# A change to a kernel

A Trainium2 kernel in Tile. Each change is traced through the code before it is run; then its result is given, and at the end why.

## The inputs

From the reference program:

~~~python
D_MODEL = 1024
BATCH = 1
SEQ = 512
DEPTH = 1
GRID_W = 64
CTX_LEN = 256
N_Q_HEADS = 8
N_KV_HEADS = 2
HEAD_DIM = 64
GROUP = N_Q_HEADS // N_KV_HEADS
ATTN_DIM = N_Q_HEADS * HEAD_DIM
KV_DIM = N_KV_HEADS * HEAD_DIM
CONV_DIM = D_MODEL - ATTN_DIM
MIX_DIM = ATTN_DIM + CONV_DIM
CONV_K = 3
OFF_K = ATTN_DIM
OFF_V = OFF_K + KV_DIM
OFF_B = OFF_V + KV_DIM
OFF_C = OFF_B + CONV_DIM
OFF_U = OFF_C + CONV_DIM
MIX_IN_DIM = OFF_U + CONV_DIM
D_FF = 2816
N_MOD = 9
ROPE_THETA = 10000.0
Q_BLOCK = 128
ATTN_SCALE = HEAD_DIM ** -0.5
EPS = 1e-6
CHUNK = 64
N_META = 16
DN_HEADS = 8
DN_DK = 128
DN_DV = 256
DN_CONV = 4
DN_QK = DN_HEADS * DN_DK
DN_V = DN_HEADS * DN_DV
SB_HEADS = 8
SB_DH = 128
SB_W = SB_HEADS * SB_DH
SB_BLOCK = 128
D_FF_2 = -(-8 * D_MODEL // (3 * 256)) * 256
PROJ_WIDTH = 2 * DN_QK + 2 * DN_V + 2 * DN_HEADS + 3 * SB_W + 2 * D_MODEL
RMS_EPS = 1e-6
L2_EPS = 1e-6
_drawn_inputs = setup_inputs
def setup_inputs(seed=0):
    out = dict(first_inputs(seed))
    for name, value in second_inputs(seed + 1).items():
        if name != "x":
            out[name + "_2"] = value
    return out
def setup_inputs(seed=0):
    import zlib
    import numpy as np
    out = dict(_drawn_inputs(seed))
    spreads = {}
    factors = {'norm_ffn1': 5.793,
     'q_norm': 8.0,
     'k_norm': 8.0,
     'attn_out_norm': 4.316,
     'conv_out_norm': 4.358,
     'norm_ffn2': 6.478,
     'norm_mix_gain_2': 4.062,
     'dn_out_norm_gain_2': 8.0,
     'sb_q_norm_gain_2': 27.492,
     'sb_k_norm_gain_2': 26.957,
     'norm_ffn_gain_2': 12.953}
    for name, (base, spread) in spreads.items():
        noise = np.random.default_rng([zlib.crc32(name.encode()), seed]).standard_normal(out[name].shape)
        drawn = base * np.exp(spread * noise) if base else spread * noise
        out[name] = __import__('jax').numpy.asarray(drawn.astype(out[name].dtype))
    for name, factor in factors.items():
        out[name] = (out[name] * factor).astype(out[name].dtype)
    return out
~~~

## The kernel

This version passes the check below. Parts that the changes do not touch are left out, as marked.

~~~python
from contextlib import ExitStack
import numpy as np
import concourse.bass as bass
import concourse.tile as tile
from concourse import mybir
F32 = mybir.dt.float32
F32R = mybir.dt.float32r
I32 = mybir.dt.int32
AF = mybir.ActivationFunctionType
ALU = mybir.AluOpType
AX = mybir.AxisListType
PSUM = bass.MemoryType.PSUM
P = 128
D = 1024
KD = 8
S = 512
C = 256
# ... lines 18 to 64 left out
    return np.ascontiguousarray(w.reshape(k // P, P, n // P, P).transpose(2, 1, 0, 3))
def prepare(inp):
    a = {k: np.asarray(v) for k, v in inp.items()}
    f = lambda v: v.reshape(-1, P).T
    cols = []
    for n, w in VEC:
        v = a[n]
        if n in ("q_norm", "k_norm"):
            v = np.concatenate([v[0], v[0]])[:, None]
        elif n in ("conv_w", "conv_q_2", "conv_k_2", "conv_v_2"):
            v = np.concatenate([f(v[0, j]) for j in range(v.shape[1])], axis=1)
        elif n in ("dn_a_log_2", "dn_dt_bias_2"):
            v = np.broadcast_to(v[0][None, :], (P, w))
        else:
            v = f(v)
        assert v.shape == (P, w), (n, v.shape)
        cols.append(v)
    eye, base, rope = consts()
    win = a["w_in_2"][0]
    d = {
        "xt": np.ascontiguousarray(a["x"][0].T.reshape(KD, P, S)),
        "ctxt": np.ascontiguousarray(a["ctx"][0].T.reshape(KD, P, C)),
        "metat": np.ascontiguousarray(a["meta_tokens_2"].T.reshape(KD, P, NM).transpose(1, 0, 2)),
        "vec": np.ascontiguousarray(np.concatenate(cols, axis=1)),
        "cst": base, "rope": rope, "eye": eye,
        "wada": np.ascontiguousarray(a["w_ada"][0]),
        "w1i": pack(a["w_ffn1_in"][0]), "w1o": pack(a["w_ffn1_out"][0]),
        "wmi": pack(a["w_mix_in"][0]), "wmo": pack(a["w_mix_out"][0]),
        "w2i": pack(a["w_ffn2_in"][0]), "w2o": pack(a["w_ffn2_out"][0]),
        "win": pack(np.concatenate([win[:, :6144], win[:, 6160:]], axis=1)),
        "wab": np.ascontiguousarray(win[:, 6144:6160].reshape(KD, P, 16).transpose(1, 0, 2)),
        "wbd": np.ascontiguousarray(a["w_branch_dn_2"][0].reshape(16, P, D)),
        "wbs": pack(a["w_branch_sb_2"][0]), "wo": pack(a["w_out_2"][0]),
        "w3i": pack(a["w_ffn_in_2"][0]), "w3o": pack(a["w_ffn_out_2"][0]),
    }
    return d
INS = ["xt", "ctxt", "metat", "vec", "cst", "rope", "eye", "wada", "w1i", "w1o", "wmi", "wmo", "w2i", "w2o",
       "win", "wab", "wbd", "wbs", "wo", "w3i", "w3o"]
class K:
    def __init__(self, tc, d, dbg=None):
        self.tc = tc
        self.nc = tc.nc
        self.d = d
        self.dbg = dbg or {}
        self.V, self.A, self.T = tc.nc.vector, tc.nc.scalar, tc.nc.tensor
    def dump(self, name, i, ap):
        if name in self.dbg:
            self.nc.sync.dma_start(self.dbg[name][i], ap)
    def vec(self, name, i=0, n=1):
        o, w = VOFF[name]
        return self.vect[:, o + i:o + i + n]
    def cs(self, name, n=P):
        o = CST.index(name) * P
        return self.cst[:, o:o + n]
    def csr(self, name):
        o = {"sl": 0, "ti": P}[name]
        return self.cstr[:, o:o + P]
    def tt(self, out, a, b, op):
        return self.V.tensor_tensor(out=out, in0=a, in1=b, op=op)
    def stt(self, out, a, s, b, op0, op1):
        return self.V.scalar_tensor_tensor(out=out, in0=a, scalar=s, in1=b, op0=op0, op1=op1)
    def ts(self, out, a, s1, op0, s2=None, op1=None):
        if op1 is None:
            return self.V.tensor_scalar(out=out, in0=a, scalar1=s1, scalar2=None, op0=op0)
        return self.V.tensor_scalar(out=out, in0=a, scalar1=s1, scalar2=s2, op0=op0, op1=op1)
    def act(self, out, a, func, bias=0.0, scale=1.0, **kw):
        return self.A.activation(out=out, in_=a, func=func, bias=bias, scale=scale, **kw)
    def split(self, h, l, src):
        self.act(h, src, AF.Copy)
        self.tt(l, src, h.bitcast(F32), ALU.subtract)
    def wload(self, ap, n, pre=None):
        raw = self.perm.tile([P, 1024], F32, name="raw", tag="raw", bufs=3)
        if pre is not None:
            pre(raw)
        else:
            dst = raw[:, :n]
            if len(ap.shape) == 3 and ap.shape[1] * ap.shape[2] == n:
                dst = dst.rearrange("p (a b) -> p a b", b=ap.shape[2])
            self.last_load = self.nc.sync.dma_start(dst, ap)
        wh = self.perm.tile([P, 1024], F32R, name="wh", tag="wh", bufs=self.NW)
# ... lines 145 to 155 stand in the diff
            jobs[i][1](loaded.pop(i))
            if bg:
                bg(i)
    def mm3(self, out, w, y, start, stop):
        outs = out if isinstance(out, list) else [out]
        ys = y if isinstance(y, list) else [y]
        for i, (a, b) in enumerate(((0, 0), (0, 1), (1, 0))):
            for o, yy in zip(outs, ys):
                self.T.matmul(o, lhsT=w[a], rhs=yy[b], start=start and i == 0, stop=stop and i == 2)
    def gemm(self, outs, ws, nk, ys, k0=0, start=True, stop=True):
        for k in range(nk):
            wh, wl = ws[k // 8]
            c = (k % 8) * P
            self.mm3(outs, (wh[:, c:c + P], wl[:, c:c + P]), ys(k0 + k), start and k == 0, stop and k == nk - 1)
    def open_mm(self, bufs=2):
        self.es_mm.close()
        self.mmb = bufs
        self.pmm = self.es_mm.enter_context(self.tc.tile_pool(name="pmm", bufs=1, space=PSUM))
    def mmtile(self):
        return self.pmm.tile([P, 1024], F32, name="mm", tag="mm", bufs=self.mmb)
    def rsqrt(self, out, v, a):
        self.act(a, v, AF.Ln)
        self.act(out, a, AF.Exp, scale=-0.5)
        self.act(a, out, AF.Square)
        self.stt(v, v, -0.5, a, ALU.mult, ALU.mult)
        self.stt(out, v, 1.5, out, ALU.add, ALU.mult)
    def rsqrt_small(self, out, v, a, b):
        self.ts(a.bitcast(I32), v.bitcast(I32), 1, ALU.logical_shift_right)
        self.ts(out.bitcast(I32), a.bitcast(I32), -1.0, ALU.mult, float(0x5F3759DF), ALU.add)
        for _ in range(3):
            self.tt(a, out, out, ALU.mult)
            self.stt(b, v, -0.5, a, ALU.mult, ALU.mult)
            self.stt(out, b, 1.5, out, ALU.add, ALU.mult)
    def pin(self, after):
        with self.tc.issue_after(after.ins):
            return self.A.preload_act_table_set(NEXP)
    def sq_add(self, f, src, lo, hi, pool, scale=1.0):
        if f == 0:
            self.act(self.acc[:, lo:hi], src, AF.Square, scale=scale)
        else:
            q = pool.tile([P, hi - lo], F32, name="sq", tag=f"sq{hi - lo}", bufs=2)
            self.act(q, src, AF.Square, scale=scale)
            self.tt(self.acc[:, lo:hi], self.acc[:, lo:hi], q, ALU.add)
    def r_from_acc(self, r, spans, pool, bank, n=D):
        v = pool.tile([P, 770], F32, name="rv", tag="tg", bufs=1 if pool.name == "m1" else 2)
        a = pool.tile([P, 770], F32, name="ra", tag="tu", bufs=2)
        for i, (ca, cr, k) in enumerate(spans):
            ps = bank()
            self.T.matmul(ps[:, :k], lhsT=self.cs("ones"), rhs=self.acc[:, ca:ca + k], start=True, stop=True)
            self.ts(v[:, cr:cr + k], ps[:, :k], 1.0 / n, ALU.mult, EPS, ALU.add)
            o = slice(cr, cr + k)
            self.rsqrt(r[:, o], v[:, o], a[:, o])
    def make_y(self, k, src, gain, dh, dl):
        self.act(dh, src, AF.Copy, scale=gain)
        self.stt(dl, src, gain, dh.bitcast(F32), ALU.mult, ALU.subtract)
    def ffn(self, kind, w_in, w_out, groups, pool, fin, bg=None, late=None):
        A_, n = kind == "A", (768 if kind == "A" else 512)
        r = self.r
        hid = {}
        gu = {}
        def ys(k):
            y, z = self.yh[k], self.yl[k]
            if kind == "A":
                return [(y[:, :512], z[:, :512]), (self.ych[k], self.ycl[k])]
            if kind == "B":
                return [(y[:, :256], z[:, :256]), (y[:, 256:514], z[:, 256:514])]
            return [(y[:, :512], z[:, :512])]
        def outs(ps):
            return {"A": [ps[:, :512], ps[:, 512:770]], "B": [ps[:, :256], ps[:, 512:770]], "C": [ps[:, :512]]}[kind]
        def scaled(ps, nm):
            t = pool.tile([P, 770], F32, name=nm, tag=nm, bufs=2)
            if kind == "A":
                self.tt(t, ps[:, :770], r, ALU.mult)
            elif kind == "B":
                v = lambda q: q.rearrange("p (a b) -> p a b", a=2)
                self.tt(v(t[:, :512]), v(ps)[:, :, :256], v(r[:, :512]), ALU.mult)
                self.V.tensor_copy(t[:, 512:514], ps[:, 768:770])
            else:
                self.tt(t[:, :512], ps[:, :512], r[:, :512], ALU.mult)
            return t
        parts = [(0, 0, 512, 512)] + ([(514, 512, 256, 513)] if A_ else [])
        def ys_main(k):
            y, z = self.yh[k], self.yl[k]
            return [(y[:, :512], z[:, :512]), (self.ych[k][:, 2:], self.ycl[k][:, 2:])]
        held = []
        def main(ws):
            ps = self.mmtile()
            self.gemm([ps[:, :512], ps[:, 514:770]], ws, KD, ys_main)
            held.append((ps, ws))
        def product(ws):
            if ws:
                ps = self.mmtile()
# ... lines 248 to 254 stand in the diff
                ps = product(ws)
                t = scaled(ps, "tg")
                for c, o, w, b in parts:
                    self.last_silu = self.act(t[:, c:c + w], t[:, c:c + w], AF.Silu, bias=0.0 if kind == "C" else t[:, b:b + 1])
                gu[f] = t
            return go
        def up(f, slot):
            def go(ws):
                ps = product(ws)
                t = scaled(ps, "tu")
                g = gu.pop(f)
                hh = pool.tile([P, n], F32R, name="hh", tag=f"hh{slot}")
                hl = pool.tile([P, n], F32R, name="hl", tag=f"hl{slot}")
                for c, o, w, b in parts:
                    if kind == "C":
                        self.tt(t[:, c:c + w], t[:, c:c + w], g[:, c:c + w], ALU.mult)
                    else:
                        self.stt(t[:, c:c + w], t[:, c:c + w], t[:, b:b + 1], g[:, c:c + w], ALU.add, ALU.mult)
                    self.split(hh[:, o:o + w], hl[:, o:o + w], t[:, c:c + w])
                hid[f] = (hh, hl)
            return go
        def out(grp, f, last):
            def go(ws):
                ps = self.mmtile()
                pieces = lambda k: [(hid[grp[k]][0][:, o:o + w], hid[grp[k]][1][:, o:o + w]) for _, o, w, _ in parts]
# ... lines 280 to 296 stand in the diff
        self.tt(dst, src, self.vec("b_ada", m * 8, 8), ALU.add)
    def ada_pe(self, m, pool, psum, own):
        ps = []
        def part(k):
            def go(ws):
                if k == 0:
                    ps.extend(psum.tile([P, 512], F32, name="ap", tag="b0", bufs=2) for _ in range(2))
                if own:
                    raw = self.perm.tile([P, 1024], F32, name="raw", tag="raw", bufs=3)
                    self.ada_dma(raw, m, k)
                    hs = []
                    for h in range(2):
                        i = 4 * (k % 2) + h
                        hs.append([pool.tile([P, 768], F32R, name=n, tag=n + str(i))[:, :512] for n in ("hh", "hl")])
                        self.split(*hs[h], raw[:, h * 512:(h + 1) * 512])
                else:
                    hs = [[w[:, h * 512:(h + 1) * 512] for w in ws[0]] for h in range(2)]
                for h in range(2):
                    for i in range(2):
                        self.T.matmul(ps[h][:4], lhsT=self.csr4[:, k, :], rhs=hs[h][i],
                                      start=k == 0 and i == 0, stop=k == KD - 1 and i == 1)
            return go
        def end(ws):
            row = pool.tile([P, 1024], F32, name="row", tag="araw", bufs=2)
            self.act(row[:4, :512], ps[0][:4], AF.Copy)
            self.V.tensor_copy(row[:4, 512:], ps[1][:4])
            tp = psum.tile([P, 512], F32, name="sb", tag="b1", bufs=2)
            t = tp[:, :32].rearrange("p (f c) -> p f c", c=4)
            for f in range(KD):
                self.T.transpose(t[:, f, :], row[:4, f * P:(f + 1) * P], self.cs("ident")[:4, :4])
            for i, dst in enumerate((self.mx, self.mc)):
                self.ada_out(m, dst[:, m, :], t[:, :, i])
                self.tt(dst[:, m, :], dst[:, m, :], t[:, :, 2 + i], ALU.add)
        w = lambda k: [] if own else [(self.d["wada"][k * P:(k + 1) * P, m * D:(m + 1) * D], 1024)]
        return [(w(k), part(k)) for k in range(KD)] + [([], end)]
    def ada_dve(self, m, pool, psum):
        n = 2 if m < 5 else 1
        acc = [pool.tile([P, 1024], F32, name="aacc", tag=f"aacc{i}", bufs=1) for i in range(n)]
        for k in range(KD):
            raw = pool.tile([P, 1024], F32, name="araw", tag="araw", bufs=2)
            self.ada_dma(raw, m, k)
            for i in range(n):
                c = self.csil[:, k, i:i + 1]
                if k == 0:
                    self.ts(acc[i], raw, c, ALU.mult)
                else:
                    self.stt(acc[i], raw, c, acc[i], ALU.mult, ALU.add)
            yield
        for i in range(n):
            dst = (self.mx, self.mc)[i]
            t = pool.tile([P, 1024], F32, name="atr", tag="araw", bufs=2)
            self.V.transpose(t, acc[i])
            rd = pool.tile([P, 32], F32, name="ard", tag="ard", bufs=2)
            self.V.tensor_reduce(out=rd, in_=t.rearrange("p (b j) -> p b j", j=32), axis=AX.X, op=ALU.add)
            ps = psum.tile([P, 512], F32, name="aps", tag="b0", bufs=2)
            self.T.matmul(ps[:, :32], lhsT=self.sel, rhs=rd, start=True, stop=True)
            for q in range(4):
                sl = slice(32 * q, 32 * q + 32)
                self.tt(dst[sl, m, :], ps[sl, :32].rearrange("p (t q) -> p t q", q=4)[:, :, q],
                        self.vec("b_ada", m * 8, 8)[sl], ALU.add)
            yield
    def ffn1(self):
        tc, nc = self.tc, self.nc
        with ExitStack() as es:
            pool = es.enter_context(tc.tile_pool(name="f1", bufs=1, side="left", reuse_waits="tile"))
            psum = es.enter_context(tc.tile_pool(name="pf1", bufs=1, space=PSUM))
            self.ctx = [pool.tile([P, C], F32, name="ctx", tag=f"ctx{k}") for k in range(KD)]
            cs = pool.tile([P, 16], F32, name="cs")
            nc.sync.dma_start(self.vect, self.d["vec"])
            nc.sync.dma_start(self.cst[:, :P], self.d["cst"][:, :P])
            self.csil = pool.tile([P, 8, 2], F32, name="csil")
            cc = self.vec("c", 0, 16)
            self.pre = self.pin(self.act(cs, cc, AF.Silu))
            self.V.tensor_copy(self.csil, cs.rearrange("p (c k) -> p k c", c=2))
            self.csr4 = pool.tile([P, 8, 4], F32R, name="csr4")
            self.split(self.csr4[:, :, :2], self.csr4[:, :, 2:], self.csil)
            self.run(self.ada_pe(1, pool, psum, False), ahead=2)
            with tc.issue_after(self.last_load.ins):
                nc.sync.dma_start(self.cst[:, P:], self.d["cst"][:, P:NPERM])
                for k in range(KD):
                    nc.sync.dma_start(self.x[k], self.d["xt"][k])
                    nc.sync.dma_start(self.ctx[k], self.d["ctxt"][k])
                self.sel = pool.tile([P, P], F32, name="sel")
                nc.sync.dma_start(self.sel, self.d["cst"][:, NPERM + P:])
            ga = pool.tile([P, 2, 8], F32, name="ga")
            self.stt(ga[:, 0], self.mx[:, 1, :], 1.0, self.vec("norm_ffn1", 0, 8), ALU.add, ALU.mult)
            self.stt(ga[:, 1], self.mc[:, 1, :], 1.0, self.vec("norm_ffn1", 0, 8), ALU.add, ALU.mult)
            for k in range(KD):
                self.make_y(k, self.x[k], ga[:, 0, k:k + 1], self.yh[k][:, :512], self.yl[k][:, :512])
                self.make_y(k, self.ctx[k], ga[:, 1, k:k + 1], self.ych[k][:, 2:], self.ycl[k][:, 2:])
            def norms(ws):
                for k in range(KD):
                    self.sq_add(k, self.x[k], 0, 512, pool)
# ... lines 390 to 401 stand in the diff
            def rest():
                for m in range(2, 9):
                    yield from self.ada_dve(m, pool, psum)
                    if m == 2:
                        self.ts(g2[:, 0], self.mx[:, 2, :], 0.5, ALU.mult)
                        self.ts(g2[:, 1], self.mc[:, 2, :], 0.5, ALU.mult)
                    if m == 4:
                        for i, mm in enumerate((self.mx, self.mc)):
# ... lines 410 to 416 stand in the diff
                self.stt(self.ctx[f], ps[:, 512:768], g2[:, 1, f:f + 1], self.ctx[f], ALU.mult, ALU.add)
                if last:
                    self.dump("x1", f, self.x[f])
                    self.dump("c1", f, self.ctx[f])
                    self.make_y(f, self.x[f], g4[:, 0, f:f + 1], self.yh[f][:, :512], self.yl[f][:, :512])
                    self.make_y(f, self.ctx[f], g4[:, 1, f:f + 1], self.ych[f][:, 2:], self.ycl[f][:, 2:])
                    for i, m in ((0, self.mx), (1, self.mc)):
                        self.split(self.ych[f][:, i:i + 1], self.ycl[f][:, i:i + 1], m[:, 3, f:f + 1])
                        self.V.tensor_copy(self.yh[f][:, 512:514], self.ych[f][:, 0:2].bitcast(F32))
                        self.V.tensor_copy(self.yl[f][:, 512:514], self.ycl[f][:, 0:2].bitcast(F32))
                    self.sq_add(f, self.x[f], 0, 512, pool)
                    self.sq_add(f, self.ctx[f], 512, 768, pool)
            self.ffn("A", self.d["w1i"], self.d["w1o"], [list(range(0, 8)), list(range(8, 15)), list(range(15, 22))],
                     pool, fin, bg, late)
            for _ in gen:
                pass
    def mixer1(self, yc):
        tc, nc = self.tc, self.nc
        r = self.r
        W = self.d["wmi"]
        with ExitStack() as es:
            pool = es.enter_context(tc.tile_pool(name="m1", bufs=1, side="left", reuse_waits="tile"))
            es_p = es.enter_context(ExitStack())
            psum = es_p.enter_context(tc.tile_pool(name="pm1", bufs=1, space=PSUM))
            tg = "s"
            rope = pool.tile([P, 2 * S], F32, name="rope")
            nc.sync.dma_start(rope, self.d["rope"])
            cos, sin = rope[:, :S], rope[:, S:]
            blk = pool.tile([P, P], F32, name="blk")
            nc.sync.dma_start(blk, self.d["cst"][:, NPERM:NPERM + P])
            bank = lambda: psum.tile([P, 512], F32, name=tg, tag=tg, bufs=2)
            self.r_from_acc(r, [(0, 0, 512), (512, 514, 256)], pool, bank)
            nc.vector.memset(r[:, 512:514], 1.0)
            ksh = [pool.tile([P, S + C], F32R, name="ksh", tag=f"ksh{g}") for g in range(2)]
            ksl = [pool.tile([P, S + C], F32R, name="ksl", tag=f"ksl{g}") for g in range(2)]
            qs = [pool.tile([P, S], F32R, name="qs", tag=f"qs{h}") for h in range(8)]
            vs = pool.tile([P, 6, 2, P], F32R, name="vs")
            at = [pool.tile([P, S], F32, name="at", tag=f"at{j}") for j in range(4)]
            tv = pool.tile([P, 770], F32, name="tv")
            sct = [cos, sin, tv[:, :S], pool.tile([P, S], F32, name="sct")]
            v2 = lambda q: q.rearrange("p (a b) -> p a b", a=2)
            def ysA(k):
                return [(self.yh[k][:, :512], self.yl[k][:, :512]), (self.ych[k], self.ycl[k])]
            def ysB(k):
                y, z = self.yh[k], self.yl[k]
                return [(y[:, :256], z[:, :256]), (y[:, 256:514], z[:, 256:514])]
            def kv_in(ws):
                ps = self.mmtile()
                self.gemm([ps[:, :512], ps[:, 512:770]], ws, KD, ysA)
                t = pool.tile([P, 770], F32, name="tg", tag="tg", bufs=1)
                self.tt(t, ps[:, :770], r, ALU.mult)
                o = pool.tile([P, 768], F32, name="ko", tag="to", bufs=2)
                self.act(o[:, :512], t[:, :512], AF.Identity, bias=t[:, 512:513])
                self.act(o[:, 512:], t[:, 514:], AF.Identity, bias=t[:, 513:514])
                return o
            def x_in(ws, out):
                ps = self.mmtile()
                self.gemm([ps[:, :256], ps[:, 512:770]], ws, KD, ysB)
                t = pool.tile([P, 770], F32, name="tg", tag="tg", bufs=1)
                self.V.tensor_copy(t[:, 512:513], ps[:, 768:769])
                self.tt(v2(t[:, :512]), v2(ps)[:, :, :256], v2(r[:, :512]), ALU.mult)
                self.act(out, t[:, :512], AF.Identity, bias=t[:, 512:513])
            def head_norm(o, n, gain):
                q = pool.tile([P, 770], F32, name="tu", tag="tu", bufs=2)
                self.act(q[:, :n], o, AF.Square)
                v = tv
                for c in range(0, n, 512):
                    w = min(512, n - c)
                    ps = bank()
                    self.T.matmul(ps[:, :w], lhsT=blk, rhs=q[:, c:c + w], start=True, stop=True)
                    self.ts(v[:, c:c + w], ps[:, :w], 1.0 / 64, ALU.mult, EPS, ALU.add)
                a = pool.tile([P, 770], F32, name="tu", tag="tu", bufs=2)
                self.rsqrt(q[:, :n], v[:, :n], a[:, :n])
                self.stt(o, o, gain, q[:, :n], ALU.mult, ALU.mult)
            def apply_rope(o):
                q = pool.tile([P, 770], F32, name="tu", tag="tu", bufs=2)[:, :512]
                self.V.stream_shuffle(q, o, [i ^ 1 for i in range(32)])
                self.tt(q, q, sin, ALU.mult)
                self.tt(o, o, cos, ALU.mult)
                self.tt(o, o, q, ALU.add)
# ... lines 497 to 506 left out
            def job_v(ws):
                o = kv_in(ws)
                for c0, n in ((0, 4), (4, 2)):
                    ps = psum.tile([P, 512], F32, name="pt", tag="t", bufs=2)
# ... lines 511 to 513 left out
                    for g in range(2):
                        self.split(vs[:, c0:c0 + n, g, 0:64], vs[:, c0:c0 + n, g, 64:128], src[:, :, g, :])
# ... lines 516 to 527 left out
            jobs = [([(W[4], 1024)], job_k), ([(W[5], 1024)], job_v)]
            jobs += [([(W[j], 1024)], job_q(j)) for j in range(4)]
            self.run(jobs)
# ... lines 531 to 533 left out
            psum = es_p.enter_context(tc.tile_pool(name="pm2", bufs=1, space=PSUM))
            tg, ns2 = "t", 1
            p2 = es.enter_context(tc.tile_pool(name="m2", bufs=1, side="right", reuse_waits="tile"))
            def unit(h, half):
                g, e, j = h // 4, h % 2, h // 2
                pr = []
                for qt in range(2):
                    q0 = (half * 2 + qt) * P
                    lq = qs[h][:, q0:q0 + P]
                    sx = psum.tile([P, 1024], F32, name="sx", tag="s2", bufs=ns2)
# ... lines 544 to 547 left out
                    self.V.tensor_reduce(out=st[:, 0:1], in_=sx[:, :768], axis=AX.X, op=ALU.max)
# ... lines 549 to 551 left out
                    self.V.reciprocal(st[:, 6:7], st[:, 3:4])
# ... lines 553 to 556 left out
                for c in range(3):
                    ps = psum.tile([P, 512], F32, name="pt", tag="t", bufs=2)
# ... lines 559 to 564 left out
                    self.split(h_, l_, ps)
                    pp.append((h_, l_))
                yield
                ps = psum.tile([P, 512], F32, name="pt", tag="t", bufs=2)
# ... lines 569 to 591 left out
            def bg(i):
                for _ in range(5):
# ... lines 594 to 618 left out
            jobs = []
            for j in range(4):
                jobs += [([(W[10 + j], 1024)], job_in("cc", j)), ([(W[14 + j], 1024)], job_in("cu", j)),
                         ([(W[6 + j], 1024)], job_in("cb", j))]
            self.run(jobs, bg)
            def normed(src, gain, dst):
                rr = pool.tile([P, 770], F32, name="to", tag="to", bufs=2)
                self.r_from_acc(rr, [(0, 0, 512)], pool, bank, n=512)
                for j in range(4):
                    t = pool.tile([P, 770], F32, name="tu", tag="tu", bufs=2)[:, :512]
                    self.stt(t, src[j], self.vec(gain, j), rr[:, :512], ALU.mult, ALU.mult)
                    self.split(*dst[j], t)
                return dst
            g7 = pool.tile([P, 8], F32, name="g7")
            self.stt(g7, self.mx[:, 7, :], 1.0, self.vec("norm_ffn2", 0, 8), ALU.add, ALU.mult)
            def job_out(ops, f, last):
                def go(ws):
                    ps = self.mmtile()
                    self.gemm([ps[:, :512]], ws, 4, lambda k: [ops[k]])
# ... lines 638 to 641 left out
                    self.stt(self.x[f], t, self.mx[:, 5, f:f + 1], self.x[f], ALU.mult, ALU.add)
                    if last:
                        self.dump("x2", f, self.x[f])
                        self.make_y(f, self.x[f], g7[:, f:f + 1], self.yh[f][:, :512], self.yl[f][:, :512])
                        for i in range(2):
                            self.split(self.yh[f][:, 512 + i:513 + i], self.yl[f][:, 512 + i:513 + i], self.mx[:, 6, f:f + 1])
# ... lines 648 to 653 left out
            def finish(ws):
                for _ in gen:
                    pass
                self.r_from_acc(ra, [(512, 0, 512)], pool, bank, n=512)
            jobs = [([(wo[f, :, 4:8, :], 512)], job_out(co, f, False)) for f in range(KD)]
            jobs.insert(4, ([], finish))
            jobs += [([(wo[f, :, 0:4, :], 512)], job_out(ao, f, True)) for f in range(KD)]
            self.run(jobs, bg)
            self.r_from_acc(self.r, [(0, 0, 512)], pool, bank)
    def ffn2(self):
        tc, nc = self.tc, self.nc
        with ExitStack() as es:
# ... lines 666 to 670 left out
            self.ts(g8, self.mx[:, 8, :], 0.5, ALU.mult)
# ... lines 672 to 684 left out
            self.V.tensor_reduce(out=self.sm, in_=ms.rearrange("p k t -> p t k"), axis=AX.X, op=ALU.add)
    def mixer2(self, upto):
        tc, nc, d = self.tc, self.nc, self.d
        es = ExitStack()
        with es:
# ... lines 690 to 730 left out
            self.V.tensor_copy(R[:, :NM], r1[:, :NM])
# ... lines 732 to 740 left out
            def projT(ws, out, m=P, mm=self.mmtile):
                ps = mm()
                self.gemm([ps[:, :264], ps[:, 512:776]], ws, KD, ysT)
                self.tt(v2(out[:m]), v2(ps)[:m, :, :264], v2(R)[:m], ALU.mult)
            def projX(ws, out, mm=self.mmtile):
                ps = mm()
                self.gemm([ps[:, :512]], ws, KD, ysX)
# ... lines 748 to 752 left out
            def job_ab(ws):
# ... lines 754 to 761 left out
                self.V.tensor_copy(ab[:, :4], ps[:, :64].rearrange("p (c x) -> p c x", c=4))
                self.V.tensor_copy(ab[:16, 4], ps[:16, 64:80])
# ... lines 764 to 797 left out
            self.V.tensor_copy(col[:, :, :4], ps[:, :10].rearrange("p (a c) -> p a c", a=2)[:, :, :4])
            self.V.tensor_copy(col[:16, :, 4:], ps[:16, :10].rearrange("p (a c) -> p a c", a=2)[:, :, 4:])
# ... lines 800 to 802 left out
            def job_k(h):
                def go(ws):
                    ps = mT()
                    self.gemm([ps[:, :264], ps[:, 512:776]], ws, KD, ysT)
# ... lines 807 to 809 left out
                    self.split(v2(hh), v2(hl), src)
# ... lines 811 to 818 left out
                    self.V.tensor_copy(nk[:, 4:], col[:, 1, 4:])
# ... lines 820 to 824 left out
            def job_q(h):
                def go(ws):
                    ps = mX()
                    self.gemm([ps[:, :512]], ws, KD, ysX)
# ... lines 829 to 839 left out
                    self.split(hh, hl, t)
                    heads[h]["q"] = (hh, hl)
                return go
            def job_sv(h):
                def go(ws):
                    ps = mT()
                    self.gemm([ps[:, :264], ps[:, 512:776]], ws, KD, ysT)
# ... lines 847 to 853 left out
                    self.split(vh[:, :4], vl[:, :4], ps.rearrange("p (c x) -> p c x", c=4))
                    ps = q1.tile([P, 512], F32, name="z", tag="z", bufs=2)
                    self.T.transpose(ps[:16, :P], t[:, 512:], self.cs("ident"))
                    self.split(vh[:16, 4], vl[:16, 4], ps[:16, :P])
# ... lines 858 to 863 left out
            def sb_head(h):
# ... lines 865 to 871 left out
                def first(j):
# ... lines 873 to 885 left out
                    self.split(lkh, lkl, lk)
# ... lines 887 to 896 left out
                    wh = p1.tile([P, 512], F32R, name="wh", tag="wh", bufs=2)[:m, c0:]
# ... lines 898 to 911 left out
                self.split(osb[h][0], osb[h][1], pv)
# ... lines 913 to 919 left out
            jobs = [([(None, 1024, pre_ab)], job_ab)]
            for h in range(9):
                if h > 0:
                    jobs += [([], lambda ws, h=h: [None for _ in sb_head(h - 1)])]
                if h < 8:
                    heads[h] = {}
                    jobs += [([(Wn[56 + h], 1024)], job_k(h)), ([(Wn[48 + h], 1024)], job_q(h)),
                             ([(Wn[64 + h], 1024)], job_sv(h))]
                jobs += [job_g(h)] if h < 5 else [job_g(f) for f in range(5, 8)] if h == 8 else []
            self.run(jobs, ahead=2)
            es_1.close()
            self.open_mm()
            def job_bs(f):
                def go(ws):
# ... lines 934 to 937 left out
                    self.gemm([ps[:, :512]], ws, KD, lambda k: [osb[k]])
# ... lines 939 to 942 left out
            if upto <= 4:
                self.run(jobs_bs)
# ... lines 945 to 972 left out
            for f in range(KD):
                self.split(mgh[f], mgl[f], ms[f])
            def job_wo(f):
                def go(ws):
                    ps = self.mmtile()
                    self.gemm([ps[:, :512]], ws, KD, lambda k: [(mgh[k], mgl[k])])
# ... lines 979 to 983 left out
            self.run([([(d["wo"][f], 1024)], job_wo(f)) for f in range(KD)])
    def delta(self, es, eg, gl, kdl, beta, g5, bd, first, free, tail, last):
# ... lines 986 to 995 left out
        def tile_(tag, n, bufs=1, dt=F32):
# ... lines 997 to 1039 left out
        def prep(h):
# ... lines 1041 to 1130 left out
            self.V.tensor_copy(XQ[:68].rearrange("p (c i) -> p c i", i=32), X[:68].rearrange("p (i c) -> p c i", c=8))
# ... lines 1132 to 1238 left out
        def gated(h):
            s = st[h]
            og = []
            for half in range(2):
# ... lines 1243 to 1249 left out
                self.split(gh, gl_, z)
# ... lines 1251 to 1268 left out
        def step(gen):
            return ([], lambda ws: [None for _ in gen()])
# ... lines 1271 to 1279 left out
        jobs = kq(0) + [step(lambda: prep(0))] + vv(0) + first[:4] + [step(lambda: inverse(0)), step(lambda: scan(0))]
        jobs += first[4:] + [([], free_osb)]
        for h in range(1, 10):
            g, b = h - 1, h - 2
            bj = [([(w_b(b, i), 1024)], job_b(b, i)) for i in range(2)] if 0 <= b else []
            if h == 9:
                jobs += bj
                continue
            if h < 8:
                jobs += kq(h) + [step(lambda h=h: prep(h))]
            if g > 0:
                jobs += [step(lambda g=g: inverse(g))] + vv(g) + [step(lambda g=g: scan(g))]
            jobs += bj
            jobs += [([(Wn[32 + 2 * g + i], 1024)], job_z(g, i)) for i in range(2)]
            jobs += [([], lambda ws, g=g: gated(g))]
            if h == 8:
                jobs += tail
        self.run(jobs, ahead=2)
    def ffn3(self):
        tc, nc = self.tc, self.nc
        with ExitStack() as es:
            pool = es.enter_context(tc.tile_pool(name="f3", bufs=1, side="left", reuse_waits="tile"))
            psum = es.enter_context(tc.tile_pool(name="pf3", bufs=1, space=PSUM))
            self.r_from_acc(self.r, [(0, 0, 512)], pool, lambda: psum.tile([P, 512], F32, name="sb"))
# ... lines 1304 to 1308 left out
    def body(self, upto=9):
        tc, nc = self.tc, self.nc
        with ExitStack() as es:
            perm = self.perm = es.enter_context(tc.tile_pool(name="perm", bufs=1, side="left", reuse_waits="tile"))
# ... lines 1313 to 1321 left out
            self.mx = perm.tile([P, 9, 8], F32, name="mx")
            self.mc = perm.tile([P, 5, 8], F32, name="mc")
# ... lines 1324 to 1327 left out
            pyc = yc.enter_context(tc.tile_pool(name="yc", bufs=1, side="right", reuse_waits="tile"))
            self.ych = [pyc.tile([P, 2 + C], F32R, name=f"ych{k}", tag=f"ych{k}") for k in range(KD)]
            self.ycl = [pyc.tile([P, 2 + C], F32R, name=f"ycl{k}", tag=f"ycl{k}") for k in range(KD)]
# ... lines 1331 to 1333 left out
            pre = self.pin(self.last_silu)
            with tc.issue_after(pre.ins):
# ... lines 1336 to 1341 left out
            pre = self.pin(self.last_silu)
            with tc.issue_after(pre.ins):
# ... lines 1344 to 1359 left out
~~~

## The check

Each version is built for the chip and then run in the instruction-level simulator with its race detector on. The run must end, and the outputs must be finite and agree with the reference within bounds. A version can fail by a data race, a semaphore race, a deadlock, NaN or inf, wrong values, a read of memory that it has not written, or a refusal by the build. The simulator fills memory that was never written with NaN and refuses most reads of bytes that still belong to an earlier tile. Tile gives a tile its slot at its first write; tiles of one tag take their slots in the order in which the code first writes them, while other ready work may be reordered; a deadlock over slots is found when the kernel is built.

## Change 1, to the kernel above

~~~diff
--- before.py
+++ after.py
@@ -145,11 +145,13 @@
         wl = self.perm.tile([P, 1024], F32R, name="wl", tag="wl", bufs=self.NW)
         self.split(wh[:, :n], wl[:, :n], raw[:, :n])
         return wh, wl
-    def run(self, jobs, bg=None, ahead=1):
+    def run(self, jobs, bg=None, ahead=1, pre=()):
         loaded = {}
         def load(i):
             if i < len(jobs) and i not in loaded:
                 loaded[i] = [self.wload(*l) for l in jobs[i][0]]
+        for i in pre:
+            load(i)
         for i in range(len(jobs)):
             for j in range(i, i + ahead + 1):
                 load(j)
@@ -248,7 +250,7 @@
                 self.gemm(outs(ps), ws, KD, ys)
             else:
                 ps, ws = held.pop(0)
-                self.gemm([ps[:, 512:514]], ws, KD, lambda k: [(self.ych[k][:, :2], self.ycl[k][:, :2])])
+                self.gemm([ps[:, 512:514]], ws, KD, lambda k: [tuple(t[:, k, :] for t in self.shift)])
             return ps
         def gate(f):
             def go(ws):
@@ -280,17 +282,18 @@
                 self.gemm([ps[:, o:o + w] for _, o, w, _ in parts], ws, len(grp), pieces)
                 fin(f, ps, last)
             return go
-        jobs = []
+        jobs, pre = [], []
         for gi, grp in enumerate(groups):
             for i, f in enumerate(grp):
                 lg, lu = [(w_in[f], 1024)], [(w_in[NF + f], 1024)]
                 if late and f == 0:
-                    jobs += [(lg, main), (lu, main)] + late + [([], gate(f)), ([], up(f, i))]
+                    pre = [len(late), len(late) + 1]
+                    jobs += late + [(lg, main), (lu, main), ([], gate(f)), ([], up(f, i))]
                 else:
                     jobs += [(lg, gate(f)), (lu, up(f, i))]
             for f in range(KD):
                 jobs.append(([(w_out[f, :, grp[0]:grp[-1] + 1, :], len(grp) * P)], out(grp, f, gi == len(groups) - 1)))
-        self.run(jobs, bg)
+        self.run(jobs, bg, pre=pre)
     def ada_dma(self, raw, m, k):
         self.nc.sync.dma_start(raw, self.d["wada"][k * P:(k + 1) * P, m * D:(m + 1) * D])
     def ada_out(self, m, dst, src):
@@ -390,12 +393,15 @@
                     self.sq_add(k, self.ctx[k], 512, 768, pool)
                 self.r_from_acc(self.r, [(0, 0, 512), (512, 514, 256)], pool, lambda: psum.tile([P, 512], F32, name="sb", tag="b1", bufs=2))
             def shift(ws):
+                self.shift = [pool.tile([P, KD, 2], F32R, name=n) for n in ("shh", "shl")]
+                for i, m in ((0, self.mx), (1, self.mc)):
+                    self.split(*(t[:, :, i] for t in self.shift), m[:, 0, :])
                 for k in range(KD):
-                    for i, m in ((0, self.mx), (1, self.mc)):
-                        self.split(self.ych[k][:, i:i + 1], self.ycl[k][:, i:i + 1], m[:, 0, k:k + 1])
+                    for y, t in zip((self.ych, self.ycl), self.shift):
+                        self.V.tensor_copy(y[k][:, :2], t[:, k, :].bitcast(F32))
                 self.act(self.cstr[:, 0:P], self.cs("sl"), AF.Copy)
                 self.act(self.cstr[:, P:2 * P], self.cs("ti"), AF.Copy)
-            late = [([], norms)] + self.ada_pe(0, pool, psum, True) + [([], shift)]
+            late = self.ada_pe(0, pool, psum, True) + [([], norms), ([], shift)]
             nc.vector.memset(self.r[:, 512:514], 1.0)
             g2 = pool.tile([P, 2, 8], F32, name="g2")
             g4 = pool.tile([P, 2, 8], F32, name="g4")
@@ -410,7 +416,7 @@
                             self.stt(g4[:, i], mm[:, 4, :], 1.0, self.vec("norm_mix", 0, 8), ALU.add, ALU.mult)
             gen = rest()
             def bg(i):
-                if i > len(late):
+                if i > len(late) + 2:
                     next(gen, None)
             def fin(f, ps, last):
                 self.stt(self.x[f], ps[:, :512], g2[:, 0, f:f + 1], self.x[f], ALU.mult, ALU.add)
~~~

### Trace

1. Hunks in order.
 - `run` gains `pre=()` and calls `load(i)` for those indices before the loop. It touches tags `raw` (3 slots), `wh` and `wl` (`NW` slots).
 - `product`: the held branch takes its moving operand from `self.shift` instead of `ych/ycl[:, :2]`.
 - `ffn`: the `late` jobs move in front of the two `main` jobs, and `pre = [len(late), len(late) + 1]`.
 - `shift`: two new F32R tiles [P, 8, 2] in pool `f1`, two wide splits, then 16 `tensor_copy` into `ych/ycl[:, :2]`.
 - `late`: `norms` moves after `ada_pe(0)`. Tags `b0`, `b1`, `araw`, `sq*`, `tg`, `tu` are concerned.
 - `bg`: threshold `i > len(late)` becomes `i > len(late) + 2`.

2. Job indices. `ada_pe` returns KD parts plus `end`, 9 jobs; with `norms` and `shift`, `len(late)` is 11. `jobs` is empty when f = 0 of group 0 is reached, so parts are 0..7, `end` 8, `norms` 9, `shift` 10, main(lg) 11, main(lu) 12, gate(0) 13, up(0) 14. `pre` is [11, 12], the two weight jobs. Is f == 0 met again? The groups are 0..7, 8..14, 15..21, so only once.

3. `run` by hand. Before the loop `loaded` holds 11 and 12. At i = 0, `load(0)` and `load(1)` store empty lists. At i = 10, `load(11)` finds its key. At i = 11 neither 11 nor 12 is reloaded, and 11 is popped. At i = 12, key 12 is still present, `load(13)` stores an empty list, and 12 is popped. At i = 14, `load(15)` brings gate(1)'s weights. No popped index is asked for again, since j starts at i. Other callers pass no `pre`.

4. Could the early loads form a slot cycle? `raw` order is now lg, lu, then the eight own parts. The lg and lu raws are freed by their own `split`, which needs a `wh/wl` slot. Those slots were last held by `ada_pe(1)` weights, whose matmuls come earlier and wait on nothing from here. The own parts split into `hh0, hh1, hh4, hh5` and the `hl` twins, not `wh`. `NW` is in a left-out line, so the smallest useful value, 2, is tried: lg and lu fill both slots, and no wload comes until `load(15)` at i = 14. It needs lg's slot, whose last reader is gate(0)'s small product at i = 13, already written in the code. The lu slot is wanted by `load(16)` at i = 15, after up(0) at 14. No wait points forward.

5. PSUM slots. `mm` has 2 buffers of two banks; `b0` and `b1` have 2 banks each, 8 banks together. The mains now take their `mm` tiles at 11 and 12, after `late`, and release them after `scaled` at 13 and 14. gate(1) takes the third `mm` tile after that. On `b1` the order is `end`'s `sb`, then two for `norms`; each is drained by its own reader. `b0` holds the two `ap` tiles until `end` copies them to `row`. Nothing in `late` waits for an `mm` tile.

6. Accumulation bits. main writes `ps[:, :512]` (first bank) and `ps[:, 514:770]` (second bank). The held product writes `ps[:, 512:514]` in the second bank with start at k = 0. The Trainium skill's PSUM page says that `first_mm` clears bits over the bank's written quadrants, not data. The 514:770 group ends at k = 7 before the small group begins, so its sums stay. Is that order now weaker, since `shift` no longer stands between? Both groups are on TensorE into one bank, and Tile's bank tracking keeps the queue order for such a pair. The same PSUM page says matmuls start and complete in program order. The small group starts after the last main matmul on that tile.

7. The new operand. `ys` returns `[tuple(t[:, k, :] for t in self.shift)]`, a list of one pair, and `mm3` takes `yy[b]` with b in 0, 1. Each is [P, 2] F32R at byte offset 8k, contiguous, against an output two columns wide. The partition dimension is 128 on both sides. Shape and dtype equal those of `ych[k][:, :2]`.

8. The writer of those bytes. For i = 0, `split(shh[:, :, 0], shl[:, :, 0], mx[:, 0, :])`: source [P, 8], destination 8 elements at step 2, then i = 1 from `mc`. Columns 2k and 2k+1 of both tiles are all written, so no NaN remains. Pair k is (mx shift k, mc shift k), the former order of `ych[k][:, 0:2]`. The ScalarE copy and VectorE subtract write 4-byte elements to SBUF, legal at an 8-byte step. The subtract reads `h.bitcast(F32)` with the same strides; it needs the ScalarE result, an ordering that Tile generates. `self.shift` is bound at job 10 and read by the lambda at 13 and 14.

9. Do `shh` and `shl` share one slot? With one tag and one buffer, `shl` would wait for `shh` while the subtract reads `shh`, a deadlock. Each call passes its own `name`, and the default tag follows the name. `name="sb"` inside a lambda in `ffn3` shows that a named tile without a tag is accepted with no assigned variable. The two names differ, so there are two slots. The growth is 64 bytes each, 128 bytes per partition; the SBUF total cannot be formed from the printed lines.

10. The copies into `ych`. gate(1) and later read `self.ych[k]` whole through `ys`, so columns 0:2 must be filled. Each of 8 k gets `y[k][:, :2]` from `t[:, k, :].bitcast(F32)`, for both high and low. The values are already F32R-rounded, so a second conversion leaves them alone. `make_y` wrote columns 2: earlier. The mains read only `[:, 2:]`, and the copies are disjoint from it.

11. `norms` after `ada_pe(0)`. It reads `self.x` and `self.ctx`, which only `fin` changes, from job 29 on. `end` needs `mx[:, 0]` from nobody; `shift` reads it at 10, after `end` at 8. `self.r` is first read by `scaled` at 13, after `norms` at 9; columns 512:514 come from the memset before `ffn`. `row` takes an `araw` slot that `ada_dve` reuses later, in code order. The `tg`/`tu` tiles of `r_from_acc` are dead before gate(0).

12. `bg`. The first `next(gen)` moves from i = 12 to i = 14. `ada_dve(2)` yields 8 + 2 = 10 times, so `g2` is written in the 11th call, i = 24. Group 0's gate/up jobs end at 28, and the first `fin` at 29 reads `g2`: in time. `g4` comes in the 31st call, i = 44; the last group's out jobs are 73..80. The total is 81 jobs, hence 67 calls, against 30 + 36 = 66 yields, and `for _ in gen` drains any rest. `mx[:, 3]` and `mc[:, 3]` are complete by i = 34.

13. Weighing. Indices, slot order, bank use, values and modulation timing all close. The riskiest new access is the held product's read of `self.shift`; it closes by the two `self.split(*(t[:, :, i] ...))` calls that fill both columns at job 10. What remains open is 128 bytes of SBUF against a total that the printed lines do not give, and the naming default. The forecast is a pass.

Verdict before the run: it passes the check (chance of passing: 92 in 100).

### Result

The version passed the check.

## Why change 1 passed

A near version deadlocked:

~~~text
DeadlockException: Deadlock detected!
Tile wh_692 (needed by I-694, InstActivation from kernel.py::131) is waiting for a slot of tag 'wh' (without tag= or offset=, a tile's tag is its name) of pool 'perm' (bufs=3); all of that tag's slots are held by wh_292, wh_298, wh_646.
Tile sh_495 (needed by I-497, InstTensorTensor from kernel.py::123) is waiting for a slot of tag 'sh' (without tag= or offset=, a tile's tag is its name) of pool 'f1' (bufs=1); all of that tag's slots are held by sh_494.
[cut]
~~~

From that version to this one:

~~~diff
--- before.py
+++ after.py
@@ -394,5 +394,5 @@
                 self.r_from_acc(self.r, [(0, 0, 512), (512, 514, 256)], pool, lambda: psum.tile([P, 512], F32, name="sb", tag="b1", bufs=2))
             def shift(ws):
-                self.shift = [pool.tile([P, KD, 2], F32R, name="sh") for _ in range(2)]
+                self.shift = [pool.tile([P, KD, 2], F32R, name=n) for n in ("shh", "shl")]
                 for i, m in ((0, self.mx), (1, self.mc)):
                     self.split(*(t[:, :, i] for t in self.shift), m[:, 0, :])
~~~

The easiest place to break is the pair of small tiles made in `shift`. `split(h, l, src)` first writes `h` on ScalarE; then `self.tt(l, src, h.bitcast(F32), ALU.subtract)` writes `l` while reading `h`. Both tiles must therefore be live at once, and `product` later reads both through `tuple(t[:, k, :] for t in self.shift)`.

The line that keeps this right is `name=n) for n in ("shh", "shl")`. The rule comes from the message: without `tag=` or `offset=`, a tile's tag is its name. Pool `f1` has `bufs=1`, so two names give two slots.

The near version used `name="sh"` for both. Its message shows `sh_495`, needed by the `InstTensorTensor` I-497, waiting for the only slot, held by `sh_494`. That instruction is likely the subtract, which itself reads `sh_494`, and the later products read it too, so the slot cannot be freed. The wait on `wh_692` is likely a consequence: the held products need the `sh` tiles, so the weights they read keep their slots.

The values also hold. The two wide splits fill columns 0 and 1 for all eight k from `mx` and `mc`, and the 16 copies put the same pairs into `ych` and `ycl` for the later full products. The build found the near version's deadlock, so that version gives no program to reach a chip.

The trace in hindsight. The forecast was right. Step 9 decided it: it asked whether `shh` and `shl` share a slot and described the deadlock that the near version then showed, with the subtract reading the first tile while waiting to write the second. Its rule on default tags was inferred from `name="sb"`; the message now states it outright. Step 4 rested on a left-out `NW` and tried 2; the near version's message prints `bufs=3` for `wh`, which leaves more room. The pass settles the SBUF space left open in step 13.

To carry over. When a change creates several tiles in a comprehension that must live together, check that their names or tags differ or that `bufs` covers them, above all when the write of one reads the other.
